# A change to a kernel

A Trainium2 kernel in raw Bass. Each change is traced through the code before it is run; then its result is given, and at the end why.

## The inputs

From the reference program:

~~~python
D_MODEL = 1024
BATCH = 1
SEQ = 256
DEPTH = 1
HEAD_DIM = 64
FOX_HEADS = 8
NSA_HEADS = 8
NSA_KV_HEADS = 2
CMP_BLOCK = 32
CMP_STRIDE = 16
CMP_HIDDEN = 256
SLC_BLOCK = 64
SLC_TOPK = 16
WINDOW = 512
Q_BLOCK = 128
N_GROUPS = 4
EXPERTS_PER_GROUP = 4
N_EXPERTS = N_GROUPS * EXPERTS_PER_GROUP
TOP_K_IN_GROUP = 2
D_EXPERT = 512
RMS_EPS = 1e-6
NEG_INF = -1e30
FORCE_SCORE = 1e4
FOX_W = FOX_HEADS * HEAD_DIM
NSA_W = NSA_HEADS * HEAD_DIM
NSA_KV_W = NSA_KV_HEADS * HEAD_DIM
IN_COLS = (FOX_W, FOX_W, FOX_W, FOX_HEADS,
           NSA_W, NSA_KV_W, NSA_KV_W, NSA_KV_W, NSA_KV_W, NSA_KV_W, NSA_KV_W, 3 * NSA_HEADS,
           D_MODEL, D_MODEL)
D_IN = sum(IN_COLS)
DEPTH_2 = 2
EXPAND = 2
MIX_WIDTH = EXPAND * D_MODEL
HG_WIDTH = MIX_WIDTH // 2
HG_HEAD_DIM = 128
HG_HEADS = HG_WIDTH // HG_HEAD_DIM
HG_CHUNK = 64
ATT_WIDTH = MIX_WIDTH - HG_WIDTH
ATT_HEAD_DIM = 64
ATT_HEADS = ATT_WIDTH // ATT_HEAD_DIM
ATT_KV_HEADS = max(1, ATT_HEADS // 8)
WINDOW_2 = 128
def setup_inputs(seed=0):
    out = dict(first_inputs(seed))
    for name, value in second_inputs(seed + 1).items():
        if name != "x":
            out[name + "_2"] = value
    return out
def setup_inputs(seed=0):
    import zlib
    import numpy as np
    out = dict(_drawn_inputs(seed))
    spreads = {}
    factors = {'norm_mix_g': 3.344,
     'fox_q_g': 8.0,
     'fox_k_g': 8.0,
     'nsa_q_g': 8.0,
     'nsa_k_g': 8.0,
     'cmp_k_pos': 3.819,
     'b_group': 22.898,
     'b_router': 30.946,
     'lb_param_2': 50.584,
     'sinks_2': 21.055,
     'cmp_v_pos': 5.132,
     'norm_ffn_g': 3.996,
     'g_pre_2': 4.814,
     'g_post_2': 7.105,
     'g_head_2': 7.11}
    for name, (base, spread) in spreads.items():
        noise = np.random.default_rng([zlib.crc32(name.encode()), seed]).standard_normal(out[name].shape)
        drawn = base * np.exp(spread * noise) if base else spread * noise
        out[name] = jnp.asarray(drawn.astype(out[name].dtype))
    for name, factor in factors.items():
        out[name] = (out[name] * factor).astype(out[name].dtype)
    return out
~~~

## The kernel

This version passes the check below. Parts that the changes do not touch are left out, as marked.

~~~python
from contextlib import ExitStack
import numpy as np
import concourse.bass as bass
from concourse import mybir
# ... lines 5 to 10 stand in the diff
S = 256
TT = S // P
D = 1024
KT = D // P
HD = 64
PAIRS = 4
EPS = 1e-6
NEG = -1e30
# ... lines 19 to 23 left out
SWA_PAIRS = 8
LB_FLOOR = 1e-20
# ... lines 26 to 31 stand in the diff
N_PANELS = PN_L2 + LAYERS * L2_PANELS
Z5 = 288
PRM = {}
# ... lines 35 to 39 left out
    _n += _w
PRM_W = _n
# ... lines 42 to 51 stand in the diff
    def __init__(self, sem, scope, off, back=0):
        self.sem, self.scope, self.off, self.back = sem, scope, off, back
    def prev(self):
        return Token(self.sem, self.scope, self.off, 1)
class Later:
    def __init__(self):
        self.token = None
# ... lines 59 to 63 left out
class Program:
# ... lines 65 to 73 left out
    def op(self, eng, fn, waits=()):
        token = self.count(eng, 1)
        self.scope.items.setdefault(eng, []).append((fn, list(waits), eng, 1))
        return token
    def dma(self, eng, fn, sem, waits=()):
        if sem not in self.sems:
            self.sems[sem] = self.ctx.enter_context(self.nc.semaphore("dma_" + sem))
        token = self.count(sem, 16)
# ... lines 82 to 157 left out
    def emit_if(self, eng, item, known):
# ... lines 159 to 161 left out
        own = [sem for sem, by in item.count.items() if by and (sem == eng or (eng == "sp" and sem.startswith("slot")))]
# ... lines 163 to 172 left out
        return any(self.uses(x, eng) if isinstance(x, Scope) else True for x in scope.items.get(eng, []))
def build(nc, panels, x_in, prm_in, lay_in, post_in, c0_in, c1_in, c2_in, out):
    ctx = ExitStack()
    with ctx:
        def sb(name, cols, dt=F32, parts=P):
            return ctx.enter_context(nc.sbuf_tensor(name, [parts, cols], dt))
        p = Program(nc, ctx)
# ... lines 180 to 186 stand in the diff
        zin = sb("zin", TT * ZB)
# ... lines 188 to 201 stand in the diff
        free = {b: [] for b in range(8)}
        def bank_waits(*bs):
            return [t for b in bs for t in free[b]]
        def tt(out_, a, b, op, waits=(), eng="dve"):
            f = V if eng == "dve" else G
            return p.op(eng, lambda *i: f.tensor_tensor(out_, a, b, op), waits)
        def ts(out_, a, s1, s2, op0, op1, waits=(), eng="dve"):
# ... lines 209 to 212 left out
        def stt(out_, a, s1, b, op0, op1, waits=()):
            return p.op("dve", lambda *i: V.scalar_tensor_tensor(out_, a, s1, b, op0, op1), waits)
        def red(out_, a, op, waits=()):
            return p.op("dve", lambda *i: V.tensor_reduce(out_, a, AX, op), waits)
        def copy(out_, a, waits=(), eng="dve"):
            if eng == "act":
                return p.op("act", lambda *i: A.activation(out_, a, ACT.Copy), waits)
            f = V if eng == "dve" else G
            return p.op(eng, lambda *i: f.tensor_copy(out_, a), waits)
        def act(out_, a, func, waits=(), **kw):
            return p.op("act", lambda *i: A.activation(out_, a, func, **kw), waits)
        def memz(ap, waits=(), eng="pool"):
            f = V if eng == "dve" else G
            return p.op(eng, lambda *i: f.memset(ap, 0.0), waits)
        def mms(triples, waits=()):
            def run(*i):
                for o, l, r, s0, s1 in triples:
                    last = T.matmul(o, l, r, start=s0, stop=s1)
                return last
            return p.op("pe", run, waits)
        def transposes(pairs, waits=()):
# ... lines 234 to 238 left out
        def bc(ap, n):
            return ap.unsqueeze(len(ap.shape)).to_broadcast(list(ap.shape) + [n])
# ... lines 241 to 244 left out
        slot_free = [[] for _ in range(RING)]
        pos = [0]
        def load_panel(index):
            s = pos[0] % RING
            pos[0] += 1
            dst = slot_ap[s]
            t = p.dma("sp", lambda *i: nc.sync.dma_start(
                dst, panels[index(*i)] if callable(index) else panels[index]), f"slot{s}", slot_free[s])
            return dst, t, s
        def k512(ap):
            return ap.rearrange("p (k n) -> p k n", k=8)
        def k1024(ap):
            return ap.rearrange("p (k n) -> p k n", k=4)
        def fm(ap, k):
# ... lines 259 to 265 stand in the diff
            for g in list(between):
                if next(g, "end") == "end":
                    between.remove(g)
# ... lines 269 to 293 stand in the diff
            t = ts(out_, ss, 1.0 / n, EPS, ALU.mult, ALU.add, waits)
            e = minus_half[0:out_.shape[0], :]
# ... lines 296 to 299 left out
        def norm_transpose(src_tokens, gain, dst_waits):
            ss, rs = stat[:, 0:2], stat[:, 2:4]
            t1 = [act(scr[:, a * D:(a + 1) * D], x3[:, a, :], ACT.Square, [*src_tokens, *dst_waits],
                      accum_out=ss[:, a:a + 1]) for a in range(TT)]
            t2 = rstd(rs, ss, D, t1)
            t3 = [ts(scr[:, a * D:(a + 1) * D], x3[:, a, :], rs[:, a:a + 1], None, ALU.mult, None, [t2, t1[a]])
                  for a in range(TT)]
            outs = []
            for b in range(4):
                q = 4 + b
# ... lines 310 to 319 stand in the diff
        t_prm = p.dma("act", lambda *i: A.dma_start(prm[:, :], prm_in), "prm")
        t_c1 = p.dma("act", lambda *i: A.dma_start(cst[:, 0:C1_W], c1_in), "cst")
# ... lines 322 to 326 left out
        def c1(name):
            return cst[:, C1[name][0]:C1[name][1]]
# ... lines 329 to 351 stand in the diff
            ss = stat[:, 32:32 + n].rearrange("p (a h) -> p a h", a=TT)
            t = tt(sq, view, view, ALU.mult, waits)
            t = red(ss, sq, ALU.add, [t])
            t = rstd(ss, ss, HD, [t])
# ... lines 356 to 363 stand in the diff
                t1 = transposes([(ps[:, b + i, f * S + a * P:f * S + (a + 1) * P],
                                  z3[:, a, col + (2 * i + f) * P:col + (2 * i + f + 1) * P], P)
                                 for f in range(2) for a in range(TT)], [*waits, *bank_waits(b + i)])
                t2 = ts(buf[:, i * 512:(i + 1) * 512], ps[:, b + i, :], gain, HD ** -0.5, ALU.mult, ALU.mult, [t1])
# ... lines 368 to 370 left out
        def k_side(dst, col, npair, gain, b, t):
            outs = []
            per = min(npair, 2)
            for i in range((npair + 1) // 2):
                t1 = transposes([(ps[:, b + i, f * S + a * P:f * S + (a + 1) * P],
                                  z3[:, a, col + (2 * i + f) * P:col + (2 * i + f + 1) * P], P)
                                 for f in range(per) for a in range(TT)], [t, *bank_waits(b + i)])
                for e in range(2):
                    rows = slice(e * HD, (e + 1) * HD)
                    d4 = dst[rows, 2 * i * 512:(2 * i + per) * 512].rearrange("p (f e t) -> p f e t", f=per, e=2)
                    t2 = ts(d4[:, :, e, :], ps[rows, b + i, 0:per * S].rearrange("p (f t) -> p f t", f=per),
# ... lines 382 to 386 left out
        ntri = c1("ntri")
# ... lines 388 to 394 stand in the diff
            k2 = k.rearrange("p (e t) -> p e t", e=2)
# ... lines 396 to 407 left out
            t = mms(m, [*waits, *bank_waits(2, 3)])
            sc = s_buf[:, j * 768:(j + 1) * 768]
            old = s_users[j]
            if forget:
                ts_ = []
                for a, lo, n in ((1, 0, S), (0, 512, P)):
                    for e in range(2):
# ... lines 415 to 420 stand in the diff
            b0 = 192 + 32 * j
# ... lines 422 to 424 left out
            m0 = red(mx[:, 0:2], sc[:, 512:768].rearrange("p (e t) -> p e t", e=2), ALU.max, ts_)
            if sink is not None:
                mx2 = mx.rearrange("p (a e) -> p a e", a=2)
                sk = sink.unsqueeze(1).to_broadcast([P, 2, 2])
                m0 = tt(mx2, mx2, sk, ALU.max, [m0, m1])
                x1 = tt(ex.rearrange("p (a e) -> p a e", a=2), sk, mx2, ALU.subtract, [m0])
            t = ts(ng_, mx, -1.0, None, ALU.mult, None, [m0, m1])
            last = []
# ... lines 433 to 445 left out
        def turn(job):
            j = job["j"]
            sc = s_buf[:, j * 768:(j + 1) * 768]
            t = transposes([(bank(4, 2)[:, i * P:(i + 1) * P], sc[:, i * P:(i + 1) * P], P) for i in range(6)],
                           [*job["probs"], *bank_waits(4, 5)])
# ... lines 451 to 454 left out
        def values(job, v, waits, evac):
# ... lines 456 to 464 left out
            t = mms(m, [job["pt"], *waits, *bank_waits(b)])
            pt_users[j] = [t]
            free[b] = evac(o, job["rec_ap"].rearrange("p (a e) -> p a e", a=2), [t, job["rec"]])
        t_fox = []
        fox = {}
        def fox_evac(pr):
            def evac(o, rec, w):
                e = tt(z3[:, :, ZFQ + pr * P:ZFQ + (pr + 1) * P].rearrange("p a (e d) -> p a e d", e=2), o,
                       bc(rec, HD), ALU.mult, w)
                t_fox.append(e)
                return [e]
            return evac
        jobs = []
        for pr in range(PAIRS):
            jobs.append((
                lambda pr=pr: scores(lambda a: buf_a[:, pr * S + a * P:pr * S + (a + 1) * P],
                                     fox_k[:, pr * 512:(pr + 1) * 512], fox["sides"], c1("causal"),
                                     forget=(2 * pr,)),
# ... lines 483 to 485 left out
        nsa = {"first": [], "last": []}
        def nsa_dst(r):
            return z3[:, :, ZNQ + r * P:ZNQ + (r + 1) * P].rearrange("p a (e d) -> p a e d", e=2)
# ... lines 489 to 495 stand in the diff
                    nsa["first"].append(e2)
                else:
                    e2 = tt(tmp, o, bc(f, HD), ALU.mult, [e1, *nsa["last"][-1:]])
                    nsa["last"].append(tt(nsa_dst(r), nsa_dst(r), tmp, ALU.add, [e2, *nsa["first"]]))
                return [e2]
            return evac
        for branch, kk, zv in ((1, slc_k, ZVS), (2, win_k, ZVW)):
# ... lines 503 to 509 stand in the diff
        def pipeline(jobs):
# ... lines 511 to 519 left out
        kv2 = buf_c[:, 0:1024].rearrange("p (c g t) -> p c g t", c=2, g=2)
# ... lines 521 to 527 stand in the diff
            cp = []
            for c in range(2):
                zc = (ZKC, ZVC)[c]
                t = transposes([(ps[:, 7, a * P:(a + 1) * P], z3[:, a, zc:zc + P], P) for a in range(TT)],
                               [*done_z[4], *bank_waits(7)])
# ... lines 533 to 551 left out
            for c in range(2):
                w, ready, s = load_panel(PN_CMP + c)
                w1 = w.rearrange("p (m n) -> p m n", m=16)
                t = mms([(ps[0:64, 7, 0:256], blk[c][:, m, :, :].rearrange("p g n -> p (g n)"), w1[:, m, :],
                          m == 0, m == 15) for m in range(16)], [ready, *bt[c], *bank_waits(7)])
# ... lines 557 to 582 left out
            t1 = transposes([(ps[0:64, 7, 0:64], kcn, 64)], [t1, *bank_waits(7)])
# ... lines 584 to 587 left out
            t = mms([(ps[:, 7, (a * 4 + r) * 64:(a * 4 + r + 1) * 64], buf_b[:, r * S + a * P:r * S + (a + 1) * P],
                      kc_bd, True, True) for a in range(TT) for r in range(PAIRS)], [*t_kc, *bank_waits(7)])
# ... lines 590 to 605 left out
            for a in range(TT):
                t = transposes([(ps[0:64, 7, r * P:(r + 1) * P], sc[:, (a * 4 + r) * 64:(a * 4 + r + 1) * 64], P)
                                for r in range(PAIRS)], [t_pc, *bank_waits(7)])
# ... lines 609 to 611 left out
                yield
# ... lines 613 to 624 stand in the diff
            tq = head_norm(heads(ZFQ, 8), 8, done_z[0])
# ... lines 626 to 636 left out
            t1 = ts(lx, lx, 0.0, None, ALU.min, None, [t])
# ... lines 638 to 642 left out
            t = mms([(ps[:, 6, 0:8], ntri[:, 0:P], lf2[:, 0:8], True, True),
                     (ps[:, 6, 8:16], ntri[:, P:2 * P], lf2[:, 0:8], True, False),
                     (ps[:, 6, 8:16], ntri[:, 0:P], lf2[:, 8:16], False, True)], [t_lf, *bank_waits(6)])
# ... lines 646 to 652 left out
        def nsa_sides():
# ... lines 654 to 657 left out
            ts_ = head_norm(heads(ZKS, 2), 2, done_z[4])
# ... lines 659 to 663 left out
        def block1_between():
            yield from fox_sides()
# ... lines 666 to 678 stand in the diff
        for n in range(4):
            def to_gate(b, src, t, n=n):
# ... lines 681 to 731 stand in the diff
            e = tt(xs, xs, ps[:, 4 + b, :], ALU.add, [t])
            free[4 + b] = [e]
# ... lines 734 to 741 stand in the diff
            return stat[:, at[0] - n:at[0]]
# ... lines 743 to 745 left out
        free[0] = [t]
# ... lines 747 to 754 left out
        first = c1("first").unsqueeze(1).to_broadcast([P, TT, 4])
# ... lines 756 to 797 left out
        t1 = ts(over, ps[:, 1, 8:12], -1.0, -float(P), ALU.mult, ALU.add, [t])
        free[1] = [t1]
        t1 = ts(over, over, 0.0, None, ALU.max, None, [t1])
        most = small(1)
        t1 = red(most, over, ALU.max, [t1])
# ... lines 803 to 817 left out
        def moe(chunk, waits):
# ... lines 819 to 914 left out
            for a in range(TT):
                for h in range(2):
                    b = 2 * a + h
                    t = mms([(ps[:, b, :], selT[:, g * S + a * P:g * S + (a + 1) * P],
                              rows_out[:, g * D + h * 512:g * D + (h + 1) * 512], g == 0, g == 3)
                             for g in range(4)], [e4, e5, *t_selT, *bank_waits(b)])
# ... lines 921 to 925 left out
        t_x2 = moe(0, t_x1)
        keep = pos[0]
        p.begin_if(flag[0:1, 0:1], [t_flag])
        t_x2 = moe(1, t_x2)
# ... lines 930 to 947 left out
        t_l3 = tt(kf_l, e_l, fl_l, ALU.subtract, [t_l2])
# ... lines 949 to 988 stand in the diff
            u1, u2 = (x.rearrange("p (a h d) -> p a h d", a=TT, h=n) for x in (t1, t2))
# ... lines 990 to 1003 left out
        swa = {"out": []}
        def swa_evac(r):
            def evac(o, rec, w):
                e = tt(zb3[:, :, ZQA + r * P:ZQA + (r + 1) * P].rearrange("p a (e d) -> p a e d", e=2), o,
                       bc(rec, HD), ALU.mult, w)
                swa["out"].append(e)
                return [e]
# ... lines 1011 to 1035 left out
        Q, K, FG = gates[:, 0:2048], gates[:, 2048:4096], buf_d[:, :]
# ... lines 1037 to 1039 left out
        for j in range(2):
# ... lines 1041 to 1045 left out
            def f_evac(b, src, t, j=j):
# ... lines 1047 to 1050 left out
                for i in range(2):
                    r = slice(c + i * S, c + (i + 1) * S)
                    t_f.setdefault(j, []).append(ts(FG[:, r], FG[:, r], one_m[:, h + i:h + i + 1],
                                                    floor_[:, h + i:h + i + 1], ALU.mult, ALU.add, [e1]))
# ... lines 1055 to 1062 stand in the diff
            return Q[:, j * 1024:(j + 1) * 1024]
        def k_of(j):
# ... lines 1065 to 1067 left out
        def level(j, lv):
            r, q, k, f = rec_[j], q_of(j), k_of(j), FG[:, j * 1024:(j + 1) * 1024]
            b = 2 + 2 * j
            t = mms([(ps[:, b + n // 4, (n % 4) * P:(n % 4 + 1) * P], k[:, n * P:(n + 1) * P],
                      q[:, n * P:(n + 1) * P], True, True) for n in range(8)],
                    [*r["q"], *r["k"], *bank_waits(b, b + 1)])
# ... lines 1074 to 1092 left out
        def cross(j):
            b = 2 + j
            t = mms([(ps[:, b, h * P:(h + 1) * P], k_of(j)[:, h * S:h * S + P], q_of(j)[:, h * S + P:(h + 1) * S],
                      True, True) for h in range(4)], [*rec_[j]["q"], *rec_[j]["k"], *bank_waits(b)])
# ... lines 1097 to 1099 left out
        def hgrn_values(j):
            m0, m1 = [], []
# ... lines 1102 to 1109 left out
            t = mms(m0 + m1, [rec_[j]["cross"], *rec_[j]["am"], *t_i, *bank_waits(b, b + 1)])
            for a in range(TT):
                e = act(zb3[:, a, ZI + j * 512:ZI + (j + 1) * 512], ps[:, b + a, :], ACT.Copy, [t])
# ... lines 1113 to 1128 stand in the diff
                for j in range(2):
                    level(j, lv)
# ... lines 1131 to 1144 left out
            t = red(ss, sq, ALU.add, [t])
            t = rstd(ss, ss, P, [t])
# ... lines 1147 to 1180 stand in the diff
              for b in range(4)]
        t2 = red(sst, ssb.rearrange("p (a h) -> p a h", a=TT), ALU.add, t1)
        t2 = rstd(rst, sst, D, [t2])
        t_x3 = []
        for b in range(4):
            a, h = b // 2, b % 2
            tmp = scr[:, b * 512:(b + 1) * 512]
            xs = x_tok[:, b * 512:(b + 1) * 512]
            e = stt(tmp, ps[:, 4 + b, :], rst[:, a:a + 1], post[:, h * 512:(h + 1) * 512], ALU.mult, ALU.mult,
# ... lines 1190 to 1196 stand in the diff
        t = p.dma("sp", lambda *i: nc.sync.dma_start(out.rearrange("o (a p) d -> p (o a) d", p=P), x3), "out", t_x3)
        p.fence("sp", [t])
        block = ctx.enter_context(nc.Block())
        @block.sync
        def _(_e):
            p.emit("sp")
        @block.tensor
        def _(_e):
            p.emit("pe")
        @block.vector
        def _(_e):
            p.emit("dve")
        @block.scalar
        def _(_e):
            p.emit("act")
# ... lines 1212 to 1217 stand in the diff
    ident = np.eye(P, dtype=f)
    ntri = -(s <= np.arange(S)[None, :]).astype(f)
    def by_query(fn):
        k2, k1 = np.arange(S)[None, :], np.arange(P)[None, :]
# ... lines 1222 to 1230 stand in the diff
        dist = (s + a * P) - (n * 16 + 31)
        ok = (dist >= 0) & (n < N_CMP)
        for r in range(PAIRS):
            for g in range(2):
# ... lines 1235 to 1241 stand in the diff
    t = np.arange(P)[None, :]
# ... lines 1243 to 1250 left out
def lay_out(x):
# ... lines 1252 to 1254 left out
    fq, fk, fv, ff, nq, kc, vc, ks, vs, kw, vw, ng, ga, gb = np.split(w, cuts, axis=1)
    nq = nq.reshape(D, 2, 4, HD).transpose(0, 2, 1, 3).reshape(D, 512)
    ng = ng.reshape(D, 2, 4, 3).transpose(0, 3, 2, 1).reshape(D, 24)
    mixed = np.concatenate([kw, vw, ff, ng, np.zeros((D, 512 - Z5), w.dtype)], 1)
    def cols(m):
        n = m.shape[1] // 512
        return list(m.reshape(KT, P, n, 512).transpose(2, 1, 0, 3).reshape(n, P, PANEL))
# ... lines 1262 to 1273 stand in the diff
    for l in range(LAYERS):
        w2 = g["w_in_2"][l]
# ... lines 1276 to 1282 stand in the diff
        pan += rows(wo[1024:].reshape(2, 8, HD, D).transpose(1, 0, 2, 3).reshape(1024, D))
# ... lines 1284 to 1321 left out
~~~

## The check

Each version is built for the chip and then run in the instruction-level simulator with its race detector on. The run must end, and the outputs must be finite and agree with the reference within bounds. A version can fail by a data race, a semaphore race, a deadlock, NaN or inf, wrong values, a read of memory that it has not written, or a refusal by the build. The simulator fills memory that was never written with NaN and refuses most reads of bytes that still belong to an earlier tile.

## Change 1, to the kernel above

~~~diff
--- before.py
+++ after.py
@@ -5,6 +5,7 @@
 from concourse.alu_op_type import AluOpType as ALU
 ACT = mybir.ActivationFunctionType
 F32 = mybir.dt.float32
+F32R = mybir.dt.float32r
 U32 = mybir.dt.uint32
 AX = mybir.AxisListType.X
 P = 128
@@ -26,6 +27,8 @@
 LEVELS = 8
 RING = 3
 PANEL = 4096
+PIECE = 512
+PIECES = 5
 PN_Z, PN_GATE, PN_CMP, PN_FOX_UP, PN_NSA_UP, PN_OUT, PN_MOE = 0, 6, 10, 12, 13, 14, 16
 PN_L2 = PN_MOE + 3 * N_EXP
 L2_PANELS = 17
@@ -42,10 +45,10 @@
 PL = {"g_pre": (0, 8), "g_head": (8, 136), "sinks": (136, 152)}
 PL_IN = 152
 PL_W = PL_IN + 3 * 8
-ZB = 4352
-C1 = {"ntri": (0, 256), "causal": (256, 1024), "alibi": (1024, 4096), "cmp": (4096, 4608), "any": (4608, 4610),
-      "first": (4610, 4614), "slot": (4614, 4742)}
-C1_W = 4742
+ZB = 3328
+C1 = {"ntri": (0, 256), "causal": (256, 1024), "dist": (1024, 1792), "cmp": (1792, 2304), "any": (2304, 2306),
+      "first": (2306, 2310), "slot": (2310, 2438)}
+C1_W = 2438
 C2 = {"band": (0, 768), "cos": (768, 832), "sin": (832, 896), "level": (896, 896 + LEVELS * P)}
 C2_W = 896 + LEVELS * P
 class Token:
@@ -180,7 +183,10 @@
         V, A, T, G = nc.vector, nc.scalar, nc.tensor, nc.gpsimd
         ring = sb("ring", RING * PANEL)
         x_tok = sb("x_tok", TT * D)
-        hT = sb("hT", KT * S)
+        op_hi = sb("op_hi", KT * S, F32R)
+        op_lo = sb("op_lo", KT * S, F32R)
+        w_hi = sb("w_hi", PIECES * PIECE, F32R)
+        w_lo = sb("w_lo", PIECES * PIECE, F32R)
         ident = sb("ident", P)
         prm = sb("prm", PRM_W)
         cst = sb("cst", max(C1_W, C2_W))
@@ -188,14 +194,13 @@
         gates = sb("gates", 16 * S)
         buf_a = sb("buf_a", 1024)
         buf_b = sb("buf_b", 1024)
-        keys = sb("keys", 3072)
+        keys = sb("keys", 2560)
         buf_c = sb("buf_c", 2048)
         buf_d = sb("buf_d", 2048)
         s_buf = sb("s_buf", 2 * 768)
         pt_buf = sb("pt_buf", 2 * 768)
         scr = sb("scr", 2048)
         stat = sb("stat", 1024)
-        s_extra = sb("s_extra", 1024)
         ps = ctx.enter_context(nc.psum_tensor("ps", [P, 8, 512], F32))
         def bank(b, n=1):
             return ps[:, b, :] if n == 1 else ps[:, b:b + n, :].rearrange("p a b -> p (a b)")
@@ -259,7 +264,7 @@
             return ap.rearrange("p (k t) -> p k t", k=k)
         def tm(ap):
             return ap.rearrange("p (a n) -> p a n", a=TT)
-        hT3 = fm(hT[:, :], KT)
+        hi3, lo3 = fm(op_hi[:, :], KT), fm(op_lo[:, :], KT)
         x3 = tm(x_tok[:, :])
         between = []
         def fill():
@@ -269,25 +274,77 @@
         def fill_all():
             while between:
                 fill()
-        def proj_token(panel, n, waits, evac):
-            w, ready, s = panel
+        def split(hi, lo, src, waits, scale=None):
+            if scale is None:
+                t1 = act(hi, src, ACT.Copy, waits)
+                t2 = tt(lo, src, hi.bitcast(F32), ALU.subtract, [t1, *waits])
+            else:
+                t1 = act(hi, src, ACT.Copy, waits, scale=scale)
+                t2 = stt(lo, src, scale, hi.bitcast(F32), ALU.mult, ALU.subtract, [t1, *waits])
+            return [t1, t2]
+        def three(o, l, r, start, stop):
+            return [(o, l[0], r[0], start, False), (o, l[0], r[1], False, False), (o, l[1], r[0], False, stop)]
+        def operand(lo_col, n):
+            return op_hi[:, lo_col:lo_col + n], op_lo[:, lo_col:lo_col + n]
+        plan = []
+        current = []
+        parts = []
+        piece_free = [[] for _ in range(PIECES)]
+        n_piece = [0]
+        def ahead(n):
+            while len(parts) < n and (current or plan):
+                if not current:
+                    index, cols = plan.pop(0)
+                    w, ready, s = load_panel(index)
+                    if cols == PIECE:
+                        views = [w[:, i * PIECE:(i + 1) * PIECE] for i in range(PANEL // PIECE)]
+                    else:
+                        views = [k512(w)[:, k, 0:cols] for k in range(KT)]
+                    current.extend((v, ready, s, cols) for v in views)
+                v, ready, s, cols = current.pop(0)
+                b = n_piece[0] % PIECES
+                n_piece[0] += 1
+                hi, lo = (x[:, b * PIECE:b * PIECE + cols] for x in (w_hi, w_lo))
+                done = split(hi, lo, v, [ready, *piece_free[b]])
+                slot_free[s] = done
+                parts.append((hi, lo, done, b))
+        def take():
+            ahead(PIECES)
+            two = [parts.pop(0), parts.pop(0)]
+            def used(t):
+                for x in two:
+                    piece_free[x[3]] = [t]
+            return [(x[0], x[1]) for x in two], [t for x in two for t in x[2]], used
+        def proj_token(n, waits, evac):
             toks = []
-            for a in range(TT):
-                t = mms([(ps[:, a, 0:n], hT3[:, k, a * P:(a + 1) * P], k512(w)[:, k, 0:n], k == 0, k == KT - 1)
-                         for k in range(KT)], [ready, *waits, *bank_waits(a)])
-                free[a] = evac(a, ps[:, a, 0:n], t)
-                toks.append(t)
-                slot_free[s] = [t]
-                fill()
+            for i in range(KT // 2):
+                w, ready, used = take()
+                for a in range(TT):
+                    m = []
+                    for j in range(2):
+                        k = 2 * i + j
+                        x = (hi3[:, k, a * P:(a + 1) * P], lo3[:, k, a * P:(a + 1) * P])
+                        m += three(ps[:, a, 0:n], x, w[j], k == 0, k == KT - 1)
+                    t = mms(m, [*ready, *waits, *(bank_waits(a) if i == 0 else [])])
+                    if i == KT // 2 - 1:
+                        free[a] = evac(a, ps[:, a, 0:n], t)
+                        toks.append(t)
+                used(t)
+                if i % 2:
+                    fill()
             return toks
-        def proj_feature(panel, waits, evac):
-            w, ready, s = panel
+        def proj_feature(waits, evac):
             for b in range(2):
-                t = mms([(ps[:, b, f * S:(f + 1) * S], k512(w)[:, k, (2 * b + f) * P:(2 * b + f + 1) * P],
-                          hT3[:, k, :], k == 0, k == KT - 1) for f in range(2) for k in range(KT)],
-                        [ready, *waits, *bank_waits(b)])
+                for f in range(2):
+                    w, ready, used = take()
+                    m = []
+                    for k in range(KT):
+                        c = slice(k % 4 * P, (k % 4 + 1) * P)
+                        w_k = tuple(x[:, c] for x in w[k // 4])
+                        m += three(ps[:, b, f * S:(f + 1) * S], w_k, (hi3[:, k, :], lo3[:, k, :]), k == 0, k == KT - 1)
+                    t = mms(m, [*ready, *waits, *(bank_waits(b) if f == 0 else [])])
+                    used(t)
                 free[b] = evac(b, ps[:, b, :], t)
-                slot_free[s] = [t]
                 fill()
             return t
         def rstd(out_, ss, n, waits):
@@ -310,10 +367,11 @@
                 t = transposes([(ps[:, q, f * S + a * P:f * S + (a + 1) * P],
                                  scr[:, a * D + (2 * b + f) * P:a * D + (2 * b + f + 1) * P], P)
                                 for f in range(2) for a in range(TT)], [*t3, *bank_waits(q)])
-                t = tt(hT3[:, 2 * b:2 * b + 2, :], ps[:, q, :].rearrange("p (f t) -> p f t", f=2),
-                       bc(gain[:, 2 * b:2 * b + 2], S), ALU.mult, [t, *dst_waits])
-                free[q] = [t]
-                outs.append(t)
+                for f in range(2):
+                    k = 2 * b + f
+                    outs += split(hi3[:, k, :], lo3[:, k, :], ps[:, q, f * S:(f + 1) * S], [t, *dst_waits],
+                                  gain[:, k:k + 1])
+                free[q] = outs[-2:]
             return outs
         t_x = p.dma("act", lambda *i: A.dma_start(x3, x_in.rearrange("o (a p) d -> p (o a) d", p=P)), "x")
         t_id = p.dma("act", lambda *i: A.dma_start(ident[:, :], c0_in), "ident")
@@ -329,23 +387,25 @@
         def c2(name):
             return cst[:, C2[name][0]:C2[name][1]]
         fox_k = keys[:, 0:2048]
-        slc_k = keys[:, 2048:2560]
-        win_k = keys[:, 2560:3072]
-        t_zk = memz(keys[:, :])
+        win_k = keys[:, 2048:2560]
+        slc_k = zin[:, TT * 2848:TT * 2848 + 512]
+        memz(keys[:, :])
+        t_zk = memz(slc_k)
         p.fence("pe", [t_id])
         p.fence("dve", [t_prm])
+        plan += [(i, PIECE if i != 2 else Z5) for i in range(PN_CMP)]
         t_h = norm_transpose([t_x], prmc("g_mix"), [])
         z3 = zin[:, 0:TT * 2848].rearrange("p (a n) -> p a n", a=TT)
         ZFQ, ZFK, ZFV, ZNQ, ZKC, ZVC, ZKS, ZVS, ZKW, ZVW, ZFF, ZNG = (
             0, 512, 1024, 1536, 2048, 2176, 2304, 2432, 2560, 2688, 2816, 2824)
         done_z = {}
-        def z_panel(n, at_):
+        def z_panel(n):
             cols = 512 if n < 5 else Z5
             def to_z(a, src, t, n=n, cols=cols):
                 e = copy(z3[:, a, n * 512:n * 512 + cols], src, [t], "act" if a == 0 else "dve")
                 done_z.setdefault(n, []).append(e)
                 return [e]
-            proj_token(load_panel(at_), cols, t_h, to_z)
+            proj_token(cols, t_h, to_z)
         def head_norm(view, heads, waits):
             n = TT * heads
             sq = scr[:, 0:n * HD].rearrange("p (a h d) -> p a h d", a=TT, h=heads)
@@ -356,8 +416,6 @@
             return tt(view, view, bc(ss, HD), ALU.mult, [t])
         def heads(col, n):
             return z3[:, :, col:col + n * HD].rearrange("p a (h d) -> p a h d", h=n)
-        def transpose_pair(dst, src, b, waits):
-            pass
         def q_side(col, buf, gain, b, waits):
             outs = []
             for i in range(2):
@@ -388,7 +446,7 @@
         cq = stat[:, 112:128].rearrange("p (a h) -> p a h", a=TT)
         o_tok = {}
         job_no = [0]
-        def scores(q, k, waits, bias, forget=None, sink=None):
+        def scores(q, k, waits, bias, forget=None, sink=None, slopes=None):
             j = job_no[0] % 2
             job_no[0] += 1
             job = {"j": j}
@@ -415,6 +473,9 @@
                         r = slice(lo + e * n, lo + (e + 1) * n)
                         ts_.append(stt(sc[:, r], bank(2, 2)[:, r], cq[:, a, forget[0] + e:forget[0] + e + 1],
                                        bias[:, r], ALU.add, ALU.add, [t, fox["cum"], *old]))
+            elif slopes:
+                ts_ = [stt(sc[:, lo:lo + n], bias[:, lo:lo + n], slopes[e], bank(2, 2)[:, lo:lo + n], ALU.mult,
+                           ALU.add, [t, *old]) for e, lo, n in ((0, 0, S), (1, S, S), (0, 512, P), (1, 640, P))]
             else:
                 ts_ = [tt(sc, bank(2, 2)[:, 0:768], bias, ALU.add, [t, *old])]
             free[2] = free[3] = [ts_[-1]]
@@ -489,7 +550,7 @@
         def nsa_evac(r, branch):
             def evac(o, rec, w):
                 f = stat[:, 256 + 8 * branch:260 + 8 * branch].rearrange("p (a e) -> p a e", a=2)
-                tmp = s_extra[:, 0:256].rearrange("p (a e d) -> p a e d", a=2, e=2)
+                tmp = buf_c[:, 1216:1472].rearrange("p (a e d) -> p a e d", a=2, e=2)
                 e1 = tt(f, rec, nsa["gates"][:, :, branch, 2 * r:2 * r + 2], ALU.mult, [*w, nsa["t_gates"]])
                 if branch == 1:
                     e2 = tt(nsa_dst(r), o, bc(f, HD), ALU.mult, [e1])
@@ -503,7 +564,7 @@
             for r in range(PAIRS):
                 jobs.append((
                     lambda r=r, kk=kk: scores(lambda a: buf_b[:, r * S + a * P:r * S + (a + 1) * P], kk,
-                                                     nsa["sides"], c1("alibi")[:, r * 768:(r + 1) * 768]),
+                                             nsa["sides"], c1("dist"), slopes=[slope(e, r) for e in range(2)]),
                     lambda job, r=r, zv=zv, branch=branch: values(
                         job, lambda kt, e: z3[:, kt, zv + e * HD:zv + (e + 1) * HD],
                         [*done_z[4], *done_z[5]], nsa_evac(r, branch))))
@@ -521,7 +582,7 @@
         blk = [buf_d[:, c * 1024:(c + 1) * 1024].rearrange("p (m g n) -> p m g n", m=16, g=2) for c in range(2)]
         kc_bd = buf_c[:, 1024:1088]
         vc_bd = buf_c[0:64, 1088:1216]
-        tmp_n = s_extra[:, :]
+        tmp_n = buf_c[:, 1472:1984]
         def compression():
             t_blk0 = memz(buf_d[:, :], t_fox)
             t_z = memz(buf_c[:, 1024:1216])
@@ -613,12 +674,12 @@
             for a in range(TT):
                 t = mms([(ps[:, 7, r * P:(r + 1) * P], pct[:, (a * 4 + r) * P:(a * 4 + r + 1) * P], vc_bd, True, True)
                          for r in range(PAIRS)], [*t_p, *t_vc, *bank_waits(7)])
-                e = tt(tmp_n[:, 512:1024].rearrange("p (h d) -> p h d", h=8),
+                e = tt(tmp_n.rearrange("p (h d) -> p h d", h=8),
                        ps[:, 7, :].rearrange("p (h d) -> p h d", h=8), bc(fc3[:, a, :], HD), ALU.mult,
                        [t, t_fc, *nsa["last"][-1:]])
                 free[7] = [e]
                 dst = z3[:, a, ZNQ:ZNQ + 512]
-                e = tt(dst, dst, tmp_n[:, 512:1024], ALU.add, [e, *nsa["first"]])
+                e = tt(dst, dst, tmp_n, ALU.add, [e, *nsa["first"]])
                 nsa["last"].append(e)
                 yield
         def fox_sides():
@@ -666,13 +727,13 @@
             yield from pipeline(jobs[:PAIRS])
             between.append(compression())
             yield from pipeline(jobs[PAIRS:])
-        z_panel(0, 0)
-        z_panel(1, 1)
-        z_panel(5, 2)
+        z_panel(0)
+        z_panel(1)
+        z_panel(5)
         between.append(block1_between())
-        z_panel(2, 3)
-        z_panel(3, 4)
-        z_panel(4, 5)
+        z_panel(2)
+        z_panel(3)
+        z_panel(4)
         between.append(nsa_sides())
         g3 = fm(gates[:, :], 16)
         t_gate = {}
@@ -681,51 +742,64 @@
                 e = act(gates[:, (4 * n + 2 * b) * S:(4 * n + 2 * b + 2) * S], src, ACT.Sigmoid, [t])
                 t_gate.setdefault(n // 2, []).append(e)
                 return [e]
-            proj_feature(load_panel(PN_GATE + n), [], to_gate)
-        def turn_512(dst, col, waits, b):
+            proj_feature([], to_gate)
+        def turn_512(at_, col, waits, b):
             outs = []
             for i in range(2):
                 t1 = transposes([(ps[:, b + i, f * S + a * P:f * S + (a + 1) * P],
                                   z3[:, a, col + (2 * i + f) * P:col + (2 * i + f + 1) * P], P)
                                  for f in range(2) for a in range(TT)], [*waits, *bank_waits(b + i)])
-                t2 = copy(dst[:, i * 512:(i + 1) * 512], ps[:, b + i, :], [t1], "act" if i else "dve")
-                free[b + i] = [t2]
-                outs.append(t2)
+                t2 = split(*operand(at_ + i * 512, 512), ps[:, b + i, :], [t1])
+                free[b + i] = t2
+                outs += t2
             return outs
-        def up(panel, src, waits, which):
-            w, ready, s = panel
-            outs = []
+        def up(at_, waits, which):
+            outs, mixed, products = [], [], []
             for i in range(4):
                 b = i % 2
-                t = mms([(ps[:, b, f * S:(f + 1) * S], k1024(w)[:, k, (2 * i + f) * P:(2 * i + f + 1) * P],
-                          src[:, k * S:(k + 1) * S], k == 0, k == 3) for f in range(2) for k in range(4)],
-                        [ready, *waits, *bank_waits(b)])
-                m0 = hT[:, 2 * i * S:(2 * i + 2) * S]
-                g0 = gates[:, (8 * which + 2 * i) * S:(8 * which + 2 * i + 2) * S]
-                tmp = s_extra[:, (i % 2) * 512:(i % 2) * 512 + 512] if which else m0
-                e = tt(tmp, ps[:, b, :], g0, ALU.mult, [t, *t_gate[which], *outs[-2:-1]])
+                w, ready, used = take()
+                m = []
+                for f in range(2):
+                    for k in range(4):
+                        m += three(ps[:, b, f * S:(f + 1) * S], tuple(x[:, k * P:(k + 1) * P] for x in w[f]),
+                                   operand(at_ + k * S, S), k == 0, k == 3)
+                t = mms(m, [*ready, *waits, *bank_waits(b)])
+                used(t)
+                products.append(t)
+                g = [gates[:, (8 * n + 2 * i) * S:(8 * n + 2 * i + 2) * S] for n in range(2)]
+                e = tt(g[which], ps[:, b, :], g[which], ALU.mult, [t, *t_gate[which]])
                 free[b] = [e]
                 if which:
-                    e = tt(m0, m0, tmp, ALU.add, [e])
+                    e = tt(g[0], g[0], g[1], ALU.add, [e, t_up0[i]])
+                    mixed.append((g[0], e))
                 outs.append(e)
-                slot_free[s] = [t]
+                if which and i < 2:
+                    outs += split(*operand(i * 512, 512), g[0], [e])
                 fill()
+            if which:
+                for i in (2, 3):
+                    outs += split(*operand(i * 512, 512), mixed[i][0], [mixed[i][1], products[-1]])
             return outs
         while len(t_fox) < PAIRS:
             fill()
-        up(load_panel(PN_FOX_UP), buf_a, turn_512(buf_a, ZFQ, t_fox, 0), 0)
+        plan += [(PN_FOX_UP, PIECE), (PN_NSA_UP, PIECE), (PN_OUT, PIECE), (PN_OUT + 1, PIECE)]
+        t_up0 = up(0, turn_512(0, ZFQ, t_fox, 0), 0)
         fill_all()
-        t_mix = up(load_panel(PN_NSA_UP), buf_b, turn_512(buf_b, ZNQ, nsa["last"], 0), 1)
-        def down(panels_, lhs, waits, b0, nk):
-            for n, load in enumerate(panels_):
-                w, ready, s = load()
-                t = mms([(ps[:, b0 + 2 * a + h, :], lhs(4 * n + k, a), k1024(w)[:, k, h * 512:(h + 1) * 512],
-                          n == 0 and k == 0, n == len(panels_) - 1 and k == 3)
-                         for k in range(4) for a in range(TT) for h in range(2)],
-                        [ready, *waits, *(bank_waits(*range(b0, b0 + 4)) if n == 0 else [])])
-                slot_free[s] = [t]
+        t_mix = up(1024, turn_512(1024, ZNQ, nsa["last"], 0), 1)
+        def out_product(waits, first, last):
+            for k in range(KT):
+                w, ready, used = take()
+                m = []
+                for h in range(2):
+                    for a in range(TT):
+                        x = (hi3[:, k, a * P:(a + 1) * P], lo3[:, k, a * P:(a + 1) * P])
+                        m += three(ps[:, 4 + 2 * a + h, :], x, w[h], first and k == 0, last and k == KT - 1)
+                t = mms(m, [*ready, *waits, *(bank_waits(4, 5, 6, 7) if first and k == 0 else [])])
+                used(t)
+                if k % 2:
+                    fill()
             return t
-        t = down([lambda: load_panel(PN_OUT), lambda: load_panel(PN_OUT + 1)], lambda k, a: hT3[:, k, a * P:(a + 1) * P], t_mix, 4, 8)
+        t = out_product(t_mix, True, True)
         t_x1 = []
         for b in range(4):
             xs = x_tok[:, b * 512:(b + 1) * 512]
@@ -734,8 +808,9 @@
             t_x1.append(e)
         t_h = norm_transpose(t_x1, prmc("g_ffn"), [])
         wr = prmc("w_route").rearrange("p (k n) -> p k n", k=KT)
-        t = mms([(ps[:, 0, a * 20:(a + 1) * 20], hT3[:, k, a * P:(a + 1) * P], wr[:, k, :], k == 0, k == KT - 1)
-                 for a in range(TT) for k in range(KT)], [*t_h, *bank_waits(0)])
+        t = mms([(ps[:, 0, a * 20:(a + 1) * 20], x[:, k, a * P:(a + 1) * P].bitcast(F32), wr[:, k, :],
+                  k == 0 and x is hi3, k == KT - 1 and x is lo3)
+                 for a in range(TT) for x in (hi3, lo3) for k in range(KT)], [*t_h, *bank_waits(0)])
         at = [384]
         def small(n):
             at[0] += n
@@ -949,40 +1024,41 @@
         cur = stat[:, 800:800 + PL_W]
         post = keys[:, 1024:2048]
         zb3 = zin[:, :].rearrange("p (a n) -> p a n", a=TT)
-        ZI, ZZ, ZQA, ZKA, ZVA, ZZA = 0, 1024, 2048, 3072, 3200, 3328
+        ZI, ZZ, ZQA, ZKA, ZVA = 0, 1024, 2048, 3072, 3200
+        za3 = tm(scr[:, :])
         level_mask = c2("level").bitcast(U32).rearrange("p (l t) -> p l t", l=LEVELS)
         slots_pre = [list(x) for x in slot_free]
-        carry_slot = [Later() for _ in range(RING)]
+        carry_slot = [[Later(), Later()] for _ in range(RING)]
+        carry_w = Later()
         carry_x = [Later() for _ in range(4)]
         p.begin_loop(LAYERS)
         pos[0] = 0
         for s in range(RING):
-            slot_free[s] = [*slots_pre[s], carry_slot[s]]
+            slot_free[s] = [*slots_pre[s], *carry_slot[s]]
         x_old = [*t_x2, *carry_x]
         for b in range(8):
             free[b] = []
         s_users[0], s_users[1], pt_users[0], pt_users[1] = [], [], [], []
+        plan += [(lambda l, n=n: l * L2_PANELS + (PN_L2 + n), PIECE if n != 2 else 256) for n in range(L2_PANELS)]
+        for b in range(PIECES):
+            piece_free[b] = [*t_x2, carry_w]
+        ahead(3)
         t_cur = p.op("dve", lambda l: V.tensor_copy(cur, lay[:, bass.ds(l * PL_W, PL_W)]),
                      [*x_old, t_l1, t_l2, t_l3])
         t_post = p.dma("act", lambda l: A.dma_start(post, post_in[l].partition_broadcast(P)), "post", x_old)
         t_A0 = memz(buf_c[:, :], x_old, "dve")
         t_h = norm_transpose([*x_old, t_cur], cur[:, 0:8], [])
-        nxt_panel = [0]
-        def layer_panel():
-            n = nxt_panel[0]
-            nxt_panel[0] += 1
-            return load_panel(lambda l: l * L2_PANELS + (PN_L2 + n))
-        def token_panel(col, n, func=None):
+        def token_panel(dst3, col, n, func=None):
             got = []
             def evac(a, src, t):
-                dst = zb3[:, a, col:col + n]
+                dst = dst3[:, a, col:col + n]
                 e = act(dst, src, func, [t]) if func is not None else copy(dst, src, [t], "act" if a else "dve")
                 got.append(e)
                 return [e]
-            proj_token(layer_panel(), n, t_h, evac)
+            proj_token(n, t_h, evac)
             return got
-        t_qa = token_panel(ZQA, 512) + token_panel(ZQA + 512, 512)
-        t_kva = token_panel(ZKA, 256)
+        t_qa = token_panel(zb3, ZQA, 512) + token_panel(zb3, ZQA + 512, 512)
+        t_kva = token_panel(zb3, ZKA, 256)
         def rope(col, n, dst, t1, t2, waits):
             half = HD // 2
             v = zb3[:, :, col:col + n * HD].rearrange("p a (h d) -> p a h d", h=n)
@@ -1055,8 +1131,8 @@
                     t_k.setdefault(j, []).append(ts(K[:, r], K[:, r], one_m[:, h + i:h + i + 1],
                                                     kf[:, h + i:h + i + 1], ALU.mult, ALU.add, [e2]))
                 return [e2]
-            proj_feature(layer_panel(), t_h, q_evac)
-            proj_feature(layer_panel(), t_h, f_evac)
+            proj_feature(t_h, q_evac)
+            proj_feature(t_h, f_evac)
         rec_ = [{"q": t_q[j], "k": t_k[j], "tot": FG[:, j * 1024:(j + 1) * 1024], "t_tot": t_f[j], "am": [t_A0]}
                 for j in range(2)]
         def q_of(j):
@@ -1113,16 +1189,15 @@
                 free[b + a] = [e]
                 hg["out"].append(e)
         hg = {"out": []}
-        def turn_half(dst, col, waits):
+        def turn_half(col, waits):
             outs = []
-            for i in range(4):
-                b = i
+            for b in range(4):
                 t = transposes([(ps[:, b, f * S + a * P:f * S + (a + 1) * P],
-                                 zb3[:, a, col + (2 * i + f) * P:col + (2 * i + f + 1) * P], P)
+                                 zb3[:, a, col + (2 * b + f) * P:col + (2 * b + f + 1) * P], P)
                                 for f in range(2) for a in range(TT)], [*waits, *bank_waits(b)])
-                e = copy(dst[:, i * 512:(i + 1) * 512], ps[:, b, :], [t], "act" if i % 2 else "dve")
-                free[b] = [e]
-                outs.append(e)
+                e = split(*operand(b * 512, 512), ps[:, b, :], [t])
+                free[b] = e
+                outs += e
             return outs
         def hgrn():
             for lv in range(LEVELS):
@@ -1147,34 +1222,18 @@
             t = tt(oh, oh, bc(ss, P), ALU.mult, [t])
             t = tt(oh, oh, zh, ALU.mult, [t, t_gz])
             hg["normed"] = t
-            for _ in range(3):
-                yield
-            hg["oT"] = turn_half(Q, ZI, [t])
             yield
-        t_za = token_panel(ZZA, 512, ACT.Silu) + token_panel(ZZA + 512, 512, ACT.Silu)
+        t_za = token_panel(za3, 0, 512, ACT.Silu) + token_panel(za3, 512, 512, ACT.Silu)
         while len(swa["out"]) < SWA_PAIRS:
             fill()
         oa = zb3[:, :, ZQA:ZQA + 1024]
-        t_oa = tt(oa, oa, zb3[:, :, ZZA:ZZA + 1024], ALU.mult, [*swa["out"], *t_za], "pool")
+        t_oa = tt(oa, oa, za3, ALU.mult, [*swa["out"], *t_za], "pool")
         between.append(hgrn())
-        t_i = token_panel(ZI, 512) + token_panel(ZI + 512, 512)
-        t_zh = token_panel(ZZ, 512, ACT.Silu) + token_panel(ZZ + 512, 512, ACT.Silu)
-        t_oaT = turn_half(scr, ZQA, [t_oa])
-        bank_waits_y = bank_waits(4, 5, 6, 7)
-        def out_part(src, waits, first, last):
-            for n in range(2):
-                w, ready, s = layer_panel()
-                for k in range(4):
-                    t = mms([(ps[:, 4 + 2 * a + h, :], src[:, (4 * n + k) * S + a * P:(4 * n + k) * S + (a + 1) * P],
-                              k1024(w)[:, k, h * 512:(h + 1) * 512], first and n == 0 and k == 0,
-                              last and n == 1 and k == 3) for a in range(TT) for h in range(2)],
-                            [ready, *waits, *(bank_waits_y if first else [])])
-                    slot_free[s] = [t]
-                    fill()
-            return t
-        out_part(scr, t_oaT, True, False)
+        t_i = token_panel(zb3, ZI, 512) + token_panel(zb3, ZI + 512, 512)
+        t_zh = token_panel(zb3, ZZ, 512, ACT.Silu) + token_panel(zb3, ZZ + 512, 512, ACT.Silu)
+        out_product(turn_half(ZQA, [t_oa]), True, False)
         fill_all()
-        t = out_part(Q, hg["oT"], False, True)
+        t = carry_w_now = out_product(turn_half(ZI, [hg["normed"]]), False, True)
         ssb = stat[:, 1008:1012]
         sst, rst = stat[:, 1012:1014], stat[:, 1014:1016]
         t1 = [act(scr[:, b * 512:(b + 1) * 512], ps[:, 4 + b, :], ACT.Square, [t], accum_out=ssb[:, b:b + 1])
@@ -1190,7 +1249,9 @@
                     [t2, t1[b], t_post])
             t_x3.append(tt(xs, xs, tmp, ALU.add, [e]))
         for s in range(RING):
-            carry_slot[s].token = slot_free[s][0].prev()
+            for i in range(2):
+                carry_slot[s][i].token = slot_free[s][i].prev()
+        carry_w.token = carry_w_now.prev()
         for b in range(4):
             carry_x[b].token = t_x3[b].prev()
         p.end_loop()
@@ -1212,6 +1273,8 @@
         @block.gpsimd
         def _(_e):
             p.emit("pool")
+def slope(g, r):
+    return 2.0 ** (-(g * PAIRS + r + 1))
 def shape_constants():
     f = np.float32
     s = np.arange(P)[:, None]
@@ -1222,9 +1285,7 @@
         return np.concatenate([fn(s + P, k2, 0), fn(s + P, k2, 1), fn(s, k1, 0), fn(s, k1, 1)], 1)
     causal = by_query(lambda q, k, e: np.where(k <= q, 0.0, NEG))
     band = by_query(lambda q, k, e: np.where((k <= q) & (q - k < 128), 0.0, NEG))
-    slope = lambda g, r: np.float32(2.0 ** (-(g * PAIRS + r + 1)))
-    alibi = np.concatenate([by_query(lambda q, k, e: np.where(k <= q, -slope(e, r) * (q - k), NEG))
-                            for r in range(PAIRS)], 1)
+    dist_ = by_query(lambda q, k, e: np.where(k <= q, k - q, NEG))
     n = np.arange(CMP_PAD)[None, :]
     cmp_, any_ = [], []
     for a in range(TT):
@@ -1235,7 +1296,7 @@
                 cmp_.append(np.where(ok, -slope(g, r) * dist, NEG))
         any_.append(ok.any(1, keepdims=True).astype(f))
     first = np.broadcast_to(np.array([4, 3, 2, 1], f), (P, 4))
-    c1 = np.concatenate([ntri, causal, alibi, *cmp_, *any_, first, np.broadcast_to(np.arange(P), (P, P))], 1).astype(f)
+    c1 = np.concatenate([ntri, causal, dist_, *cmp_, *any_, first, np.broadcast_to(np.arange(P), (P, P))], 1).astype(f)
     half = HD // 2
     freq = np.float32(10000.0) ** (-np.arange(half, dtype=f) / np.float32(half))
     ang = [((s + a * P).astype(f) * freq[None, :]).astype(f) for a in range(TT)]
@@ -1262,12 +1323,17 @@
     def rows(m):
         n = m.shape[0] // 512
         return list(m.reshape(n, 4, P, D).transpose(0, 2, 1, 3).reshape(n, P, PANEL))
+    def tiles(m):
+        n = m.shape[1] // 512
+        return list(m.reshape(KT, P, n, 4, P).transpose(2, 1, 3, 0, 4).reshape(n, P, PANEL))
+    def up_tiles(m):
+        return [m.reshape(4, P, 8, P).transpose(1, 2, 0, 3).reshape(P, PANEL)]
     pan = cols(fq) + cols(fk) + cols(mixed) + cols(fv) + cols(nq) + cols(np.concatenate([kc, vc, ks, vs], 1))
-    pan += cols(ga) + cols(gb)
+    pan += tiles(ga) + tiles(gb)
     for nme in ("cmp_k_w1", "cmp_v_w1"):
         pan.append(g[nme][0].reshape(16, P, 256).transpose(1, 0, 2).reshape(P, PANEL))
-    pan += rows(g["w_fox_up"][0])
-    pan += rows(g["w_nsa_up"][0].reshape(2, 4, HD, D).transpose(1, 0, 2, 3).reshape(512, D))
+    pan += up_tiles(g["w_fox_up"][0])
+    pan += up_tiles(g["w_nsa_up"][0].reshape(2, 4, HD, D).transpose(1, 0, 2, 3).reshape(512, D))
     pan += rows(g["w_out"][0])
     for e in range(N_EXP):
         pan += cols(g["w_gate"][0, e]) + cols(g["w_up"][0, e]) + rows(g["w_down"][0, e])
@@ -1276,7 +1342,7 @@
         qh, fh, ih, zh, qa, ka, va, za = np.split(w2, np.cumsum([1024, 1024, 1024, 1024, 1024, 128, 128]), axis=1)
         pair = lambda m: m.reshape(-1, 2, 8, HD).transpose(0, 2, 1, 3).reshape(-1, 1024)
         qa, za = pair(qa), pair(za)
-        qh, fh = cols(qh), cols(fh)
+        qh, fh = tiles(qh), tiles(fh)
         pan += cols(qa) + cols(np.concatenate([ka, va, np.zeros((D, 256), w2.dtype)], 1))
         pan += [qh[0], fh[0], qh[1], fh[1]] + cols(za) + cols(ih) + cols(zh)
         wo = g["w_out_2"][l]
~~~

### Trace

1. Hunks in order.
- `F32R`, `PIECE = 512`, `PIECES = 5` added; `ZB` 4352 to 3328; `alibi` replaced by `dist`, `C1_W` 2438.
- `hT` replaced by `op_hi`, `op_lo` (2048 F32R each); `w_hi`, `w_lo` (2560 each) added; `keys` 2560; `s_extra` removed.
- `split`, `three`, `operand`, `ahead`, `take` added; `proj_token` and `proj_feature` consume split pieces in banks 0, 1.
- `norm_transpose` evacuates banks 4 to 7 through `split`.
- `slc_k` moves into `zin`; two memsets; `plan` gets panels 0 to 9.
- `scores` gets a `slopes` branch; `tmp` and `tmp_n` move into `buf_c`.
- `turn_512`, `up`, `out_product` read and write `op_hi`/`op_lo`; the mix lives in `gates`.
- The router matmul runs over `hi3` then `lo3`.
- Layer loop: `za3` in `scr`, two carries a slot, `carry_w`, `ahead(3)`, 17 panels planned; `turn_half` writes the operand buffers.
- Host: `slope`, `dist_`, `tiles`, `up_tiles`.

2. Space, in floats a partition. Added: 2048 + 5120 = 7168. Removed: `zin` 2048, `keys` 512, `s_extra` 1024; `cst` falls from 4742 to max(2438, 1920) = 2438, 2304 less. Net growth is 1280 floats, 5120 bytes. Printed tensors: ring 12288, x_tok 2048, operands 4096, pieces 5120, ident 128, cst 2438, zin 6656, gates 4096, buf_a and buf_b 2048, keys 2560, buf_c and buf_d 4096, s_buf and pt_buf 3072, scr 2048, stat 1024. The sum is 51718 floats, 206872 bytes, against about 212992 usable. That leaves 6120 bytes for `prm` and `lay`, whose widths are left out, so the total cannot be formed.

3. Removed names. `hT`, `hT3` and `down` disappear. Does `moe` use them? Its body is mostly left out; the diff leaves it untouched, and its printed lines use `selT` and `rows_out`. No printed line keeps a removed name.

4. Legality of `split`. `act(hi, src, ACT.Copy, waits, scale=scale)` writes F32R, with a pointer `gain[:, k:k + 1]` as scale in `norm_transpose`. The DVE op writes F32R `lo` and takes one PSUM input at most. The Trainium skill (ScalarE activation tables) says only that Copy gets its own operand handling in the compiler back end. Whether a pointer scale on Copy or an F32R output is accepted, the Trainium skill does not say; this stays an open build risk.

5. PSUM in `split` from a bank. In `norm_transpose`, bank q = 4: f = 0 gives ACT read t1a of columns 0:256, then DVE read t2a waiting on t1a. Then f = 1 gives ACT read t1b of columns 256:512 with waits `[t, *dst_waits]` only. Does anything order t1b against t2a? ACT issues t1b straight after t1a, and t2a starts when t1a completes. t1b does not wait on t2a, and t2a does not wait on t1b. The Trainium skill (PSUM — Partial Sum Buffer) states that two engines on one bank and quadrant at once collide, a ScalarE read with a VectorE read included, even on disjoint columns. Both cover 128 partitions of bank 4. The pair is unordered, and it arises in the first call, `t_h = norm_transpose([t_x], prmc("g_mix"), [])`, for each of banks 4 to 7. The old code had one DVE reader a bank. This is a bank conflict on the printed lines, unless `p.emit` (left out) adds waits.

6. Release of that bank. `free[q] = outs[-2:]` holds t1b and t2b. t2a precedes t2b on the DVE queue, and both only read. The next PE write is covered by the later tokens. In `turn_512` and `turn_half` one `split` reads a whole bank, and DVE waits on `t1`: ordered.

7. Piece ring. The first `take` splits pieces 0 to 4 into b = 0..4 and pops 0, 1; `used(t)` sets `piece_free[0]` and `piece_free[1]` to the a = 1 matmul. The second `take` adds pieces 5, 6 into b = 0, 1, waiting on that token, and pops 2, 3. The third adds 7, 8 into b = 2, 3, freed just before. Matmuls complete in program order (the Trainium skill, TensorE: Matmul & The Clock Gate), so the last token covers a = 0 too. `slot_free[s] = done` ends as the eighth piece's pair before `load_panel` reuses s.

8. Counts. Each `proj_token` takes 8 pieces, `proj_feature` 8, `up` 8, `out_product` 16. Block 1 uses six z panels and four gate panels, matching `range(PN_CMP)` = 10, with index 2 the `Z5` panel as `z_panel(5)` runs third. The layer uses 3 + 4 + 2 + 2 + 2 token and feature panels plus 4 out panels, 17 in all.

9. Accumulation. `proj_token` keeps a = 0 and a = 1 in separate banks, with start only at k = 0. `proj_feature` and `up` finish group f = 0 before f = 1 starts. The router starts at `k == 0 and x is hi3` and finishes each a before the next. No open group loses its bits.

10. Overwrites of `op_hi` by `turn_512(0, ...)`. The split waits `[t1]`, a PE transpose issued after the last gate matmul, so the readers are done. In `up` with `which` = 1, pieces 0, 1 overwrite columns 0:1024, last read by the first `up`; `e` follows a later matmul. Columns 1024:2048 wait on `products[-1]`, which closes that overwrite.

11. `slc_k` spans zin 5696:6208, inside 6656 and past `z3`. The first `memz(keys[:, :])` drops its token; `t_zk` is the next Pool op, and the use of `t_zk` is left out.

12. `tmp` at buf_c 1216:1472 and `tmp_n` at 1472:1984 avoid `kv2`, `kc_bd` and `vc_bd`. Other uses of `buf_c` in `compression` are left out.

13. `slopes` branch. Columns 0:256 and 256:512 are e = 0, 1 for a = 1; 512:640 and 640:768 are e = 0, 1 for a = 0, as `by_query` lays them out. slope × (k − q) equals the old bias, and NEG × 2⁻⁸ stays finite and hugely negative.

14. `za3` in `scr`. Its evacuations wait only on `[t]`. `scr` was earlier used by `norm_transpose`, covered through `t_h`, and possibly by `rope` and the hgrn `sq`, whose definitions are left out. A second race is possible there, later in the program.

15. Weighing. The build risks of steps 2 and 4 would come first but are not shown by any printed line. Step 5 is an unordered ACT and DVE pair on one PSUM bank, present on every schedule and met at the first `norm_transpose`; it depends on the detector counting a read with a read. The `scr` reuse of step 14 is only possible and comes later. The forecast is a data race by PSUM bank conflict.

Verdict before the run: it fails with a data race (chance of passing: 27 in 100).

### Result

The version failed with a data race.

~~~text
PsumBankConflict: PSUM bank conflict (core 0): DVE READ(ps) and the earlier Activation READ(ps) both use PSUM bank 4, partitions 0-31, and nothing orders them: the earlier instruction is Activation instruction #10 and engine DVE is only synchronized with Activation instructions through #9.
Prior Instruction I-6919 : ACT Activation out=[dt.float32r@op_hi_set+256:[[2048, 128], [1, 256]]] in=[dt.float32@ps_set+2304:[[4096, 128], [1, 256]], 0, dt.float32@prm_set+1:[[512, 128], [1, 1]], 0] func=ActivationFunctionType.Copy  update:S[done_act]++1
Current Instruction I-4443 : DVE TensorScalarPtr wait:S[done_pe]>=1 out=[dt.float32r@op_lo_set:[[2048, 128], [1, 256]]] in=[dt.float32@ps_set+2048:[[4096, 128], [1, 256]], dt.float32@prm_set:[[512, 128], [1, 1]], dt.float32@op_hi_set:[[2048, 128], [1, 256]]] op0=AluOpType.mult reverse0=False op1=AluOpType.subtract reverse1=False apply_transpose=False is_tensor_scalar_addr=False is_scalar_tensor_tensor=True is_tensor_tensor_scan=False negate_second_output=False  update:S[done_dve]++1
~~~

## Trying a fix

Step 5 found it: Activation #10 (ps+2304) is t1b, the DVE TensorScalarPtr at ps+2048 is t2a, and #9 is t1a. A repair must make t1b wait for t2a in bank 4, and likewise in banks 5 to 7; other printed splits read a bank once.

~~~diff
--- before.py
+++ after.py
@@ -370,5 +370,6 @@
                 for f in range(2):
                     k = 2 * b + f
-                    outs += split(hi3[:, k, :], lo3[:, k, :], ps[:, q, f * S:(f + 1) * S], [t, *dst_waits],
+                    outs += split(hi3[:, k, :], lo3[:, k, :], ps[:, q, f * S:(f + 1) * S],
+                                  [t, *dst_waits, *(outs[-2:] if f else [])],
                                   gain[:, k:k + 1])
                 free[q] = outs[-2:]
~~~

For f = 1 the ACT read now waits on both tokens of f = 0, so each bank is read in the order t1a, t2a, t1b, t2b. No cycle arises, since t2a needs only t1a and the transposes. No tensor grows and `outs` keeps its length. What remains is a fault hidden behind the first, above all the `scr` reuse by `za3` or a left-out use of `buf_c`; these are possible but unshown, so passing is likelier. Chance of passing: 74 in 100.

The patched version passed the check.

The run confirms the cure: in banks 4 to 7 the second ScalarE copy now follows the first VectorE read; the patched version was not run on a chip. The patch gives up the overlap that was the fault. "must make t1b wait for t2a" is too strong: t2a waiting for t1b would also order the pair. Splits in `turn_512` and `turn_half` read a bank twice, not "once", ordered by the `t1` inside `split`.

## Why change 1 failed

The rule comes from the Trainium skill (PSUM — Partial Sum Buffer): two engines must not use one bank and quadrant at once, reads and disjoint columns included. Before the change one VectorE `tt` was the bank's only reader in `norm_transpose`. A chip can meet the fault: by the same page, where the two reads overlap they raise a collision error and mostly return wrong data.

The trace in hindsight. Step 5 decided it and holds: it named the bank, the two engines and the unordered pair. The result settles its proviso on the left-out `p.emit` (no such wait was added) and step 15's doubt whether a read with a read counts.

The build accepted the space of step 2 and the F32R outputs and pointer scale on Copy of step 4. Step 4 is mistaken about what its page says of the pointer scale: that page states that bias and scale work as immediates or as per-partition SBUF pointers, whichever table is read. Steps 3, 11, 12 and 14 rested in part on left-out lines. The second race that step 14 thought possible, over `za3` in `scr`, did not show: the patched version leaves those lines as they were and passed the check.

To carry over. When one access to a PSUM bank is replaced by accesses from several engines, check every pair from two different engines on that bank and quadrant, reads and writes alike, for an order made by waits, direct or through other instructions, and not only the pair on the same columns.
